# A change to a kernel

A Trainium2 kernel in raw Bass. Each change is traced through the code before it is run; then its result is given, and at the end why.

## The inputs

From the reference program:

~~~python
D_MODEL = 2048
BATCH = 1
SEQ = 256
DEPTH = 1
MIX_WIDTH = D_MODEL
POOL_WIDTH = MIX_WIDTH // 2
POOL_WINDOWS = (2, 4, 8, 16)
POOL_GROUP = POOL_WIDTH // len(POOL_WINDOWS)
FOX_WIDTH = MIX_WIDTH - POOL_WIDTH
FOX_HEADS = 8
FOX_HEAD_DIM = FOX_WIDTH // FOX_HEADS
Q_BLOCK = 128
IN_COLS = POOL_WIDTH + 3 * FOX_WIDTH + FOX_HEADS
N_MEM = 256
XATTN_HEADS = 4
XATTN_HEAD_DIM = D_MODEL // XATTN_HEADS
PEER_HEADS = 8
PEER_KEYS = 128
PEER_EXPERTS = PEER_KEYS * PEER_KEYS
PEER_QUERY_DIM = 256
PEER_HALF = PEER_QUERY_DIM // 2
PEER_TOPK = 16
PEER_TOKEN_CHUNK = 128
EPS = 1e-6
kernel_name = "hymba_pool_fox_peer_layer"
_drawn_inputs = setup_inputs
def setup_inputs(seed: int = 0) -> dict:
    key = jax.random.key(seed)
    ks = jax.random.split(key, 24)
    n = jax.random.normal
    D = D_MODEL
    f32 = jnp.float32
    return {
        "x": n(ks[0], (BATCH, SEQ, D), f32),
        "mem": n(ks[1], (BATCH, N_MEM, D), f32),
        "mix_norm": 1.0 + 0.05 * n(ks[2], (DEPTH, D), f32),
        "w_in": n(ks[3], (DEPTH, D, IN_COLS), f32) * D ** -0.5,
        "b_forget": 3.0 + 0.1 * n(ks[4], (DEPTH, FOX_HEADS), f32),
        "pool_w": n(ks[5], (DEPTH, len(POOL_WINDOWS), POOL_GROUP, POOL_GROUP), f32) * POOL_GROUP ** -0.5,
        "pool_scale": 1.0 + 0.1 * n(ks[6], (DEPTH, POOL_WIDTH), f32),
        "w_out": n(ks[7], (DEPTH, MIX_WIDTH, D), f32) * MIX_WIDTH ** -0.5,
        "xattn_norm": 1.0 + 0.05 * n(ks[8], (DEPTH, D), f32),
        "mem_norm": 1.0 + 0.05 * n(ks[9], (DEPTH, D), f32),
        "xattn_wq": n(ks[10], (DEPTH, D, D), f32) * D ** -0.5,
        "xattn_wk": n(ks[11], (DEPTH, D, D), f32) * D ** -0.5,
        "xattn_wv": n(ks[12], (DEPTH, D, D), f32) * D ** -0.5,
        "xattn_wo": n(ks[13], (DEPTH, D, D), f32) * D ** -0.5,
        "peer_norm": 1.0 + 0.05 * n(ks[14], (DEPTH, D), f32),
        "peer_wq": n(ks[15], (DEPTH, D, PEER_HEADS * PEER_QUERY_DIM), f32) * D ** -0.5,
        "peer_sub_keys": n(ks[16], (DEPTH, PEER_HEADS, 2, PEER_KEYS, PEER_HALF), f32) * PEER_HALF ** -0.5,
        "peer_u": n(ks[17], (DEPTH, PEER_EXPERTS, D), f32) * D ** -0.5,
        "peer_v": n(ks[18], (DEPTH, PEER_EXPERTS, D), f32) * 0.3,
        "final_norm": 1.0 + 0.05 * n(ks[19], (D,), f32),
    }
def setup_inputs(seed=0):
    import zlib
    import numpy as np
    out = dict(_drawn_inputs(seed))
    spreads = {}
    factors = {'b_forget': 24.424, 'xattn_norm': 5.683, 'mem_norm': 4.429, 'peer_norm': 6.705}
    for name, (base, spread) in spreads.items():
        noise = np.random.default_rng([zlib.crc32(name.encode()), seed]).standard_normal(out[name].shape)
        drawn = base * np.exp(spread * noise) if base else spread * noise
        out[name] = __import__('jax').numpy.asarray(drawn.astype(out[name].dtype))
    for name, factor in factors.items():
        out[name] = (out[name] * factor).astype(out[name].dtype)
    return out
~~~

## The kernel

This version passes the check below. Parts that the changes do not touch are left out, as marked.

~~~python
import concourse.bass as bass
from concourse import mybir
from contextlib import ExitStack
class Steps:
    def __init__(self, engine, semaphore, passed=None):
        self.engine, self.semaphore, self.passed, self.n = engine, semaphore, passed, 0
    def __call__(self, instruction, apart=False):
        instruction.then_inc(self.semaphore, 1)
        self.n, self.steps = self.n + 1, self.steps + 1
        self.engine.wait_ge(self.semaphore, self.n)
        if apart:
            self.engine.sem_inc(self.passed, 1)
# ... lines 13 to 23 left out
):
    F32, F32R, BF16, U32 = mybir.dt.float32, mybir.dt.float32r, mybir.dt.bfloat16, mybir.dt.uint32
    ALU, ACT, AX = mybir.AluOpType, mybir.ActivationFunctionType, mybir.AxisListType
    P = 128
    S, D = x.shape[1], x.shape[2]
    TT = S // P
    KT = D // P
    PW = pool_scale.shape[1]
    FH = b_forget.shape[1]
    FD = (D - PW) // FH
# ... lines 34 to 36 left out
    XT = D // XH // P
    XSCALE, FSCALE = float(D // XH) ** -0.5, float(FD) ** -0.5
    PH = peer_sub_keys.shape[1]
    KEYS = peer_sub_keys.shape[3]
    TOP = 16
    EPS = 1e-6
    LOW, MASKED = -3.0e38, -1.0e30
    assert TT == 2 and FD == P and XT == 4 and KEYS == P and S == mem.shape[1]
    CW, KC = 512, 2
# ... lines 46 to 48 left out
    CT = CW // P
# ... lines 50 to 52 left out
    for name, cols in (("in", PW + 3 * (D - PW)), ("k", D), ("v", D), ("out", D), ("q", D), ("o", D), ("peer", D)):
        ITEMS[name] = (at, cols // CW)
        at += cols // CW
    LAST = at - 1
    T_IN = (PW + 2 * (D - PW)) // CW
# ... lines 58 to 61 left out
    KB = 1024
    at_h, at_t1, at_t2 = base, base + 16 * KB, base + 48 * KB
    at_k, at_v, at_f = base + 80 * KB, base + 96 * KB, base + 120 * KB
    at_raw, at_split, at_small = base + 140 * KB, base + 156 * KB, base + 188 * KB
    small = [at_small]
    def put(name, shape, dt, offset=None):
        size = 4 if dt != BF16 else 2
        for n in shape[1:]:
            size *= n
        if offset is None:
            offset, small[0] = small[0], small[0] + (size + 31) // 32 * 32
        return nc.alloc_sbuf_tensor_at(name, shape, dt, offset=offset)
    h = put("h", [P, TT, D], F32, at_h)
    t1_hi, t1_lo = put("t1_hi", [P, KT, S], F32R, at_t1), put("t1_lo", [P, KT, S], F32R, at_t1 + 16 * KB)
    t2_hi, t2_lo = put("t2_hi", [P, KT, S], F32R, at_t2), put("t2_lo", [P, KT, S], F32R, at_t2 + 16 * KB)
    raw = put("raw", [P, RING, KC, CW], F32, at_raw)
    SLOTS = 3 * RING
    praw = put("praw", [P, SLOTS, KC, CW], F32, at_raw)
    t2f = put("t2f", [P, KT, S], F32, at_t2)
    w_hi = put("w_hi", [P, RING, KC, CW], F32R, at_split)
    w_lo = put("w_lo", [P, RING, KC, CW], F32R, at_split + 16 * KB)
    poolw = put("poolw", [P, len(WINDOWS), GT, GT * P], F32, at_t2)
    inv = put("inv", [P, len(WINDOWS), S], F32, at_t2 + 8 * KB)
    diff = put("diff", [P, len(WINDOWS) * GT, S], F32, at_t2 + 12 * KB)
    sel = put("sel", [FH, FH, P], F32, at_t2 + 20 * KB)
    sel_r = put("sel_r", [FH, FH, P], F32R, at_t2 + 24 * KB)
    cum = put("cum", [FH, S], F32, at_t2 + 28 * KB)
    cum_hi = put("cum_hi", [FH, S], F32R, at_t2 + 29 * KB)
    cum_lo = put("cum_lo", [FH, S], F32R, at_t2 + 30 * KB)
    wf = put("wf", [P, KT, FH], F32, at_t2 + 31 * KB)
    wf_hi = put("wf_hi", [P, KT, P], F32R, at_f)
    wf_lo = put("wf_lo", [P, KT, P], F32R, at_f + 8 * KB)
    normed = put("normed", [P, TT, D], F32, at_k)
    memk = put("memk", [P, KT, S], F32, at_k)
    hn = put("hn", [P, TT, D], F32, at_k)
    foxT = put("foxT", [P, PW // P + 2 * FH, S], F32, at_v)
    memv = put("memv", [P, TT, D], F32, at_v)
    peer_gain = put("peer_gain", [P, D], F32, at_v)
    scores = put("scores", [P, TT, PH * 2 * KEYS], F32, at_v)
    skT = put("skT", [P, PH * 2, KEYS], F32, at_v + 16 * KB)
    foxv = put("foxv", [P, TT, FH * P], F32, at_f)
    foxs = put("foxs", [P, FH, 3 * P], F32, at_f + 8 * KB)
    pad = 16
    winA = put("winA", [P, GT, pad + S], F32, at_f + 8 * KB)
    winB = put("winB", [P, GT, pad + S], F32, at_f + 8 * KB + 2304)
    fz, fa, fe, fones = (put(n, [FH, S], F32, at_f + (16 + k) * KB) for k, n in enumerate(("fz", "fa", "fe", "fones")))
    hs = put("hs", [P, 2, TT, CW], F32, at_f)
    qs = put("qs", [P, 2, XT, S], F32, at_f)
    xp = put("xp", [P, XH, TT, S], F32, at_f + 8 * KB)
    xpT = put("xpT", [P, 2, TT, S], F32, at_f)
# ... lines 112 to 118 stand in the diff
    BATCHES = P // WB
    HS = TOP * PH
    v_parts = (put("v_low", [P, 2, D], F32, at_t2 + 16 * KB), put("v_high", [P, 2, D], F32, at_split + 16 * KB),
               put("v_more", [P, 2, D], F32, at_k), put("v_last", [P, 1, D], F32, at_f))
    u_parts = (u_ring, put("u_mid", [P, 2, D], F32, at_t2), put("u_high", [P, 1, D], F32, at_f))
    VS = 4
# ... lines 125 to 136 stand in the diff
    junk = put("junk", [P, 2, CW], BF16)
    NG = 4 * KT + PW // P
    gain_rows = put("gain_rows", [NG, P], F32)
    gains = put("gains", [P, NG], F32)
    G_MIX, G_MEM, G_X, G_PEER, G_POOL = 0, KT, 2 * KT, 3 * KT, 4 * KT
    bf = put("bf", [FH, 1], F32)
    warm = put("warm", [P, 1], F32)
    sq = put("sq", [P, TT, 4], F32)
    ss = put("ss", [P, TT], F32)
    rt = put("rt", [P, TT], F32)
    rstd = put("rstd", [P, TT], F32)
# ... lines 148 to 153 left out
    lists = put("lists", [P, 3, TT, HS], F32, small[0] - 3 * KB)
# ... lines 155 to 158 left out
    cur = put("cur", [P, 2, KEYS], F32, at_f + 8 * KB)
    rest = put("rest", [P, 2, KEYS], F32, at_f + 9 * KB)
    top = put("top", [P, 2, TOP], F32)
    top_at = put("top_at", [P, 2, TOP], U32)
    cand = put("cand", [P, TOP, TOP], F32, at_f + 10 * KB)
    cand_rest = put("cand_rest", [P, TOP, TOP], F32, at_f + 11 * KB)
# ... lines 165 to 167 left out
    hot = put("hot", [P, 2, TOP, TOP], F32, at_f + 12 * KB)
# ... lines 169 to 180 left out
    diag = put("diag", [P, 4, P], F32, at_f + 14 * KB)
# ... lines 182 to 185 left out
    with ExitStack() as ctx:
        acc = ctx.enter_context(nc.psum_tensor("acc", [P, 2, 2, CW], F32))
        misc = ctx.enter_context(nc.psum_tensor("misc", [P, 4, CW], F32))
# ... lines 189 to 191 left out
        sk_landed, pgain_landed, fgain_landed, out_landed = sem("sk_landed"), sem("pgain_landed"), sem("fgain_landed"), sem("out_landed")
# ... lines 193 to 213 left out
        late_landed = [sem(f"late_landed{s}") for s in range(V2S)]
# ... lines 215 to 217 left out
        dot_done, gelu_done, wts_ready, diag_ready, v_used = sem("dot_done"), sem("gelu_done"), sem("wts_ready"), sem("diag_ready"), sem("v_used")
        y_gained, y_rstd = sem("y_gained"), sem("y_rstd")
        y_done, y_added, y_squared, y_var, y_root, y_ready = sem("y_done"), sem("y_added"), sem("y_squared"), sem("y_var"), sem("y_root"), sem("y_ready")
        dve_step, act_step, pool_step, passed = sem("dve_step"), sem("act_step"), sem("pool_step"), sem("passed")
        x_squared, table_ready, zero_ready, v_added, y_scaled = sem("x_squared"), sem("table_ready"), sem("zero_ready"), sem("v_added"), sem("y_scaled")
# ... lines 223 to 226 left out
        HW = CW // 2
        WKC = KC * CW // HW
        FIRST = ITEMS["peer"][0]
        def head_chunk(slot, kt, col, width):
            at = kt * HW + col
            return slot[:, at // CW, at % CW:at % CW + width]
# ... lines 233 to 238 left out
        TILE0 = PH * TOP
        def v_slot(i):
            return v_parts[i // 2][:, i % 2, :]
# ... lines 242 to 250 left out
        def last_dot(slot):
            return max(n for n in range(GROUPS * TOP) if u_index(n) == slot)
        def scatters(p):
            if p < PH:
                return range(0)
            if p >= GROUPS - WHOLE:
                return range(BATCHES + 8 * (p - GROUPS + WHOLE), BATCHES + 8 * (p - GROUPS + WHOLE + 1))
            return range(min(3 * (p - PH), BATCHES), min(3 * (p - PH) + 3, BATCHES))
        def u_turn(n):
            if n < 2 * TOP:
# ... lines 261 to 268 stand in the diff
            if p < 2:
                return range(0)
            return range(8 * (p - 2), 8 * (p - 1)) if p < PH else range(48 + 10 * (p - PH), 58 + 10 * (p - PH))
        def score_batch(b):
            return (b * HW, HW) if b < 2 else ((b - 1) * CW, CW)
        @block.sync
        def _(sp):
            def item(n, w, i, first=False, chunks=range(CH)):
                for j in chunks:
                    if not (first and j < RING):
                        sp.wait_ge((lo_even, lo_odd)[j % 2], n * HALF + (j // 2 - 1))
                    sp.dma_start(raw[:, j % RING, :, :],
                                 w[:, j * KC:(j + 1) * KC, bass.ts(i, CW)]).then_inc(raw_landed[j % RING], 16)
            for t in range(TT):
                sp.dma_start(h[:, t, :], x[0, t * P:(t + 1) * P, :]).then_inc(x_landed[t], 16)
            n0, _ = ITEMS["in"]
            item(n0, w_in_r, 0, first=True, chunks=range(1))
            for v, r in ((mix_norm, G_MIX), (mem_norm, G_MEM), (xattn_norm, G_X), (peer_norm, G_PEER), (pool_scale, G_POOL)):
                v2 = v.rearrange("o (k p) -> (o k) p", p=P)
                sp.dma_start(gain_rows[r:r + v2.shape[0], :], v2).then_inc(small_landed, 16)
            item(n0, w_in_r, 0, first=True, chunks=range(1, CH))
            item(1, w_in_r, 1)
            sp.dma_start(wf[:, :, :], w_in_r[:, :, PW + 3 * FH * P:]).then_inc(gate_landed, 16)
            sp.dma_start(bf[:, :], b_forget.rearrange("o f -> f o")).then_inc(gate_landed, 16)
            item(2, w_in_r, 2)
            sp.dma_start(poolw[:, :, :, :], pool_w[0].rearrange("g (c p) d -> p g c d", p=P)).then_inc(pool_landed, 16)
            item(3, w_in_r, 3)
            sp.wait_ge(tr_ready, PAIRS)
            for t in range(TT):
                sp.dma_start(normed[:, t, :], mem[0, t * P:(t + 1) * P, :]).then_inc(mem_landed, 16)
            with sp.Fori(4, ITEMS["in"][1]) as i:
                item(i, w_in_r, i)
            for name, w in (("k", w_k_r), ("v", w_v_r), ("out", w_out_r), ("q", w_q_r)):
                n0, items = ITEMS[name]
                with sp.Fori(0, items) as i:
# ... lines 304 to 306 left out
            sp.wait_ge(xpT_done, XH)
            sp.dma_start(skraw[:, :, :], peer_sub_keys[0].rearrange("h c k d -> k (h c) d")).then_inc(sk_landed, 16)
            item(n0, w_o_r, 0, chunks=range(HALF, CH))
            sp.wait_ge(xo_done, 2 * XH)
            sp.dma_start(peer_gain[:, :], peer_norm[0:1, :].to_broadcast([P, D])).then_inc(pgain_landed, 16)
            with sp.Fori(1, items) as i:
                item(i + n0, w_o_r, i)
            n0, items = ITEMS["peer"]
            for c in range(PC):
                i, j, u = c // CH, c % CH, c % SLOTS
                if c < RING:
                    sp.wait_ge((lo_even, lo_odd)[u % 2], n0 * HALF + (u // 2 - 1))
                elif c < SLOTS:
                    sp.wait_ge(chunk_used, n0 * CH - HALF + (u % RING + 1))
                else:
                    sp.wait_ge(peer_used, c - SLOTS + 1)
                if i == 0:
                    kt = j % HALF * WKC
                    sp.dma_start(praw[:, u, :, :].rearrange("p k (a c) -> p (k a) c", c=HW),
                                 w_peer_r[:, kt:kt + WKC, j // HALF * HW:(j // HALF + 1) * HW]).then_inc(peer_landed[u], 16)
                else:
                    sp.dma_start(praw[:, u, :, :], w_peer_r[:, j * KC:(j + 1) * KC, i * CW:(i + 1) * CW]).then_inc(peer_landed[u], 16)
            for t in range(DENSE):
                if t < 3:
                    sp.wait_ge(dot_done, last_dot(t) + 1)
                else:
                    sp.wait_ge(tile_used, t - 2)
                sp.dma_start(u_ring[:, t % 3, :], v_rows[(FROM + t) * KEYS:(FROM + t + 1) * KEYS, :]).then_inc(tile_landed[t % 3], 16)
                if t == 8:
                    sp.wait_ge(dot_done, GROUPS * TOP)
                    sp.dma_start(final_gain[:, :], final_norm.rearrange("(o d) -> o d", o=1).to_broadcast([P, D])).then_inc(fgain_landed, 16)
            for c in range(TT):
# ... lines 339 to 345 stand in the diff
            step = Steps(pool, pool_step)
            step(nc.gpsimd.memset(ident[:, :], 0.0))
            nc.gpsimd.affine_select(out=ident[:, :], in_=ident[:, :], compare_op=ALU.not_equal, fill=1.0,
                                    base=0, pattern=[[-1, P]], channel_multiplier=1).then_inc(consts, 1)
            def low_parts(n, half, chunks=None):
                for j in chunks or range(half * HALF, half * HALF + HALF, 2):
                    pool.wait_ge(hi_done, n * CH + (j + 1))
                    nc.gpsimd.tensor_tensor(w_lo[:, j % RING, :, :], raw[:, j % RING, :, :],
                                            w_hi[:, j % RING, :, :].bitcast(F32), ALU.subtract).then_inc(lo_even, 1)
# ... lines 355 to 388 left out
            def gather_v(n, slot, landed):
                last = FROM * KEYS - 1 if n // TOP < GROUPS - WHOLE else KEYS * KEYS - 1
                nc.gpsimd.indirect_dma_start(
                    out=v_slot(slot), out_offset=None, in_=v_rows,
# ... lines 393 to 398 left out
            for p in range(1, GROUPS):
                pool.wait_ge(routed, p + 1)
                share = v_share(p)
                for k in range(TOP):
                    gather_u(p, k)
                    for n in share[k * len(share) // TOP:(k + 1) * len(share) // TOP]:
                        if n >= VS:
                            pool.wait_ge(v_used, n - VS + 1)
                        elif n == 2:
                            pool.wait_ge(peer_used, PC - CH)
# ... lines 409 to 415 stand in the diff
                    pool.wait_ge(v_used, TILE0 - VS + m + 1)
                else:
                    pool.wait_ge(dot_done, GROUPS * TOP)
                gather_v(TILE0 + m, m % V2S, late_landed[m % V2S])
        @block.scalar
        def _(act):
            def high_parts(n, half, first=False, chunks=None):
                for j in chunks or range(half * HALF, half * HALF + HALF):
                    act.wait_ge(raw_landed[j % RING], n * (2 * 16) + 16 * (j // RING + 1))
                    if not first:
                        act.wait_ge(chunk_used, n * CH + (j - RING + 1))
                    nc.scalar.activation(w_hi[:, j % RING, :, :], raw[:, j % RING, :, :], ACT.Copy).then_inc(hi_done, 1)
# ... lines 428 to 435 left out
            def pair_hi(pair, bank, hi, kt, gain):
                act.wait_ge(tr_ready, pair + 1)
                for kk in range(2):
                    ins = nc.scalar.activation(hi[:, bass.ds(kt + kk, 1), :], misc[:, bank, kk * S:(kk + 1) * S], ACT.Copy,
                                               scale=gains[:, bass.ds(kt + (gain + kk), 1)])
# ... lines 441 to 446 left out
            nc.scalar.activation(normed[:, 1, D // 2:], h[:, 1, D // 2:], ACT.Square, accum_out=sq[:, 1, 1:2]).then_inc(x_squared, 1)
# ... lines 448 to 450 left out
            nc.scalar.activation(normed[:, 1, 0:D // 2], h[:, 1, 0:D // 2], ACT.Copy, scale=rstd[:, 1:2]).then_inc(normed_ready[1], 1)
            high_parts(0, 0, first=True, chunks=range(1))
            act.wait_ge(gains_ready, 1)
            for p in range(PAIRS):
                pair_hi(PAIR0["x"] + p, p % 4, t1_hi, 2 * p, G_MIX)
                if p == 0:
                    nc.scalar.activation(normed[:, 1, D // 2:], h[:, 1, D // 2:], ACT.Copy, scale=rstd[:, 1:2]).then_inc(normed_ready[1], 1)
# ... lines 458 to 468 left out
            nc.scalar.activation(wf_hi[:, :, 0:FH], wf[:, :, :], ACT.Copy).then_inc(wf_hi_done, 1)
# ... lines 470 to 473 left out
            nc.scalar.activation(fe[:, :], fa[:, :], ACT.Exp, scale=-1.0).then_inc(act_step, 1)
# ... lines 475 to 477 left out
            for i in range(4):
                square_sums(lambda t: normed[:, t, i * CW:(i + 1) * CW], i, i, fresh=i == 0)
# ... lines 480 to 483 left out
            nc.scalar.activation(normed[:, 1, :], normed[:, 1, :], ACT.Copy, scale=rstd[:, 1:2]).then_inc(normed_ready[1], 1)
            high_parts(T_IN + 1, 1)
            high_parts(T_IN + 2, 0)
            for g in range(len(WINDOWS)):
                act.wait_ge(poolT_done, g + 1)
                for dt in range(GT):
                    col = G_POOL + g * GT + dt
                    ins = nc.scalar.activation(t1_hi[:, g * GT + dt, :], misc[:, g, dt * S:(dt + 1) * S], ACT.Copy,
                                               scale=gains[:, col:col + 1])
                ins.then_inc(tr_hi, 1)
            for p in range(PAIRS):
                act.wait_ge(tr_ready, PAIR0["mem"] + p + 1)
                for kk in range(2):
                    ins = nc.scalar.activation(t2_hi[:, 2 * p + kk, :], misc[:, p % 4, kk * S:(kk + 1) * S], ACT.Copy,
                                               scale=gains[:, G_MEM + 2 * p + kk:G_MEM + 2 * p + kk + 1])
# ... lines 499 to 503 left out
            for f in range(FH):
                if f == FH // 2:
                    high_parts(n0 + 1, 1)
                for t in range(TT):
                    part = foxs[:, f, t * P:(2 * t + 1) * P]
                    nc.scalar.activation(part, part, ACT.Exp, bias=fneg[:, f, t:t + 1], scale=FSCALE,
# ... lines 510 to 513 left out
            def fox_hi(f):
                act.wait_ge(fo_done, f + 1)
                nc.scalar.activation(t1_hi[:, PW // P + f, :], misc[:, 2 + f % 2, 0:S], ACT.Copy).then_inc(fo_hi, 1)
# ... lines 517 to 528 left out
            def residual_items(name, hi, gain, pair0, squares0):
                n0, items = ITEMS[name]
                for i in range(items):
# ... lines 532 to 537 left out
                    nc.scalar.activation(h[:, :, i * CW:(i + 1) * CW], hs[:, i % 2, :, :], ACT.Copy).then_inc(h_copied, 1)
                    square_sums(lambda t: hs[:, i % 2, t, :], i, i + squares0)
            def x_exps(i):
                q = i % 2
                for t in range(TT):
                    act.wait_ge(xneg_ready, i * TT + t + 1)
                    nc.scalar.activation(xp[:, i, t, :], misc[:, 2 * q + t, 0:S], ACT.Exp, bias=xneg[:, q, t:t + 1],
                                         scale=xfac[:, t:t + 1], accum_out=xsum[:, q, t:t + 1]).then_inc(xexp_done, 1)
# ... lines 546 to 556 left out
            for u in range(2 * XH):
                act.wait_ge(xo_done, u + 1)
                nc.scalar.activation(t1_hi[:, 2 * u:2 * u + 2, :], xo_bank(u).rearrange("p (a s) -> p a s", a=2),
                                     ACT.Copy).then_inc(xo_hi, 1)
# ... lines 561 to 563 left out
            root(4)
            def gate_exp(g):
                act.wait_ge(nbest_ready, g + 1)
                nc.scalar.activation(exps[:, :], best[:, :], ACT.Exp, bias=neg_best[:, 0:1],
                                     accum_out=exp_sum[:, 0:1]).then_inc(gexp_done, 1)
            def diagonals(ns):
                for n in ns:
                    act.wait_ge(wts_ready, n // TOP + 1)
                    if n >= 4:
                        act.wait_ge(v_used, n - 3)
# ... lines 574 to 580 stand in the diff
            def weights_T(b):
                c, t = b // BATCHES, b % BATCHES * WB
                act.wait_ge(wT_done, b + 1)
                nc.scalar.activation(wT[c][:, :, t:t + WB], acc[:, 0, b % 2, 0:WB * DENSE].rearrange("p (t x) -> p x t", x=DENSE),
                                     ACT.Copy).then_inc(wT_copied, 1)
            def gelu(g, q, c):
                act.wait_ge(dots_summed, g + 1)
                nc.scalar.activation(acts[:, q, :], dot_sums[:, q, :], ACT.Gelu, scale=rstd[:, c:c + 1]).then_inc(gelu_done, 1)
            def period(p):
# ... lines 590 to 595 left out
                        weights_T(b)
                gelu(p, p % 2, p // PH)
            def finish(c):
                for i in range(4):
                    act.wait_ge(y_added, 4 * c + i + 1)
                    if c or i >= 2:
                        act.wait_ge(y_squared, 4 * c + i - 1)
                    nc.scalar.activation(junk[:, i % 2, :], y_sum[:, c, i * CW:(i + 1) * CW], ACT.Square,
                                         accum_out=sq[:, c, i:i + 1]).then_inc(y_squared, 1)
# ... lines 605 to 611 stand in the diff
                    act.wait_ge(ps_done, TT * i)
                if i == 0:
                    nc.scalar.activation(pq[:, 0, CT // 2:, :], acc[:, 1, 0, :].rearrange("p (c s) -> p c s", s=S), ACT.Copy).then_inc(acc_free, 1)
                    return
                nc.scalar.activation(pq[:, i % 2, :, :], acc[:, (i + 1) % 2, :, :].rearrange("p b (c s) -> p (b c) s", s=S),
                                     ACT.Copy).then_inc(acc_free, 1)
            def peer_scores(b):
                at, width = score_batch(b)
                act.wait_ge(rstd_ready, 4)
                for t in range(TT):
                    act.wait_ge(ps_done, b * TT + t + 1)
                    ins = nc.scalar.activation(scores[:, t, at:at + width], misc[:, 2 * (b % 2) + t, 0:width], ACT.Copy, scale=rstd[:, t:t + 1])
                ins.then_inc(scores_ready, 1)
            act.wait_ge(peer_used, HALF)
            nc.scalar.activation(pq[:, 0, 0:2, P:S], acc[:, 0, 1, 0:2 * P].rearrange("p (c s) -> p c s", s=P), ACT.Copy).then_inc(head_read, 1)
# ... lines 627 to 629 left out
            nc.scalar.activation(scores[:, 1, at:at + width], misc[:, 1, 0:width], ACT.Copy, scale=rstd[:, 1:2]).then_inc(second_scores, 1)
# ... lines 631 to 636 left out
            evacuate_queries(2)
            peer_scores(3)
            gelu(0, 0, 0)
            evacuate_queries(items - 1)
            peer_scores(items)
            gate_exp(2)
            gelu(1, 1, 0)
            gate_exp(3)
            for p in range(2, GROUPS):
# ... lines 646 to 655 stand in the diff
            step = Steps(dve, dve_step, passed=passed)
            def low_parts(n, half, chunks=None):
                for j in chunks or range(half * HALF + 1, half * HALF + HALF, 2):
                    dve.wait_ge(hi_done, n * CH + (j + 1))
                    nc.vector.tensor_tensor(w_lo[:, j % RING, :, :], raw[:, j % RING, :, :],
                                            w_hi[:, j % RING, :, :].bitcast(F32), ALU.subtract).then_inc(lo_odd, 1)
            def reciprocal_root(k, sums):
                if sums is not None:
                    dve.wait_ge(squares, sums)
                    step(nc.vector.tensor_reduce(ss[:, :], sq[:, :, :], AX.X, ALU.add))
                nc.vector.tensor_scalar(ss[:, :], ss[:, :], 1.0 / D, EPS, ALU.mult, ALU.add).then_inc(var_ready, 1)
                dve.wait_ge(root_ready, k)
                nc.vector.reciprocal(rstd[:, :], rt[:, :]).then_inc(rstd_ready, 1)
                dve.wait_ge(rstd_ready, k)
            def pair_lo(done, count, bank, hi, lo, kt, gain):
                dve.wait_ge(done, count)
                for kk in range(2):
                    ins = nc.vector.scalar_tensor_tensor(
                        lo[:, bass.ds(kt + kk, 1), :], misc[:, bank:bank + 1, kk * S:(kk + 1) * S],
                        gains[:, bass.ds(kt + (gain + kk), 1)], hi[:, bass.ds(kt + kk, 1), :].bitcast(F32),
                        ALU.mult, ALU.subtract)
# ... lines 677 to 691 left out
            step(nc.vector.tensor_tensor_reduce(out=normed[:, 1, 0:D // 2], in0=h[:, 1, 0:D // 2], in1=h[:, 1, 0:D // 2], scale=1.0, scalar=0.0,
                                                op0=ALU.mult, op1=ALU.add, accum_out=sq[:, 1, 0:1]))
# ... lines 694 to 696 left out
            for half in range(2):
                cols = slice(half * D // 2, (half + 1) * D // 2)
                nc.vector.tensor_scalar(normed[:, 0, cols], h[:, 0, cols], rstd[:, 0:1], None, ALU.mult).then_inc(normed_ready[0], 1)
# ... lines 700 to 729 left out
            nc.vector.scalar_tensor_tensor(fa[:, :], fz[:, :], -1.0, fz[:, :], ALU.mult, ALU.max).then_inc(fa_ready, 1)
            dve.wait_ge(fa_ready, 1)
            step(nc.vector.tensor_scalar(fz[:, :], fz[:, :], 0.0, None, ALU.min))
            def window_diff(g):
# ... lines 734 to 741 left out
                step(nc.vector.tensor_tensor(b[:, :, pad:], a[:, :, pad:], row, ALU.mult))
# ... lines 743 to 753 left out
            nc.vector.tensor_scalar(normed[:, 0, :], normed[:, 0, :], rstd[:, 0:1], None, ALU.mult).then_inc(normed_ready[0], 1)
            low_parts(T_IN + 1, 0, chunks=(1,))
            evacuate(T_IN, 0, foxv[:, :, 0:CW])
# ... lines 757 to 760 left out
            step(nc.vector.tensor_tensor_scan(fa[:, :], fones[:, :], fz[:, :], 0.0, ALU.mult, ALU.add))
            step(nc.vector.tensor_scalar(cum[:, :], fa[:, :], -1.0 / FSCALE, None, ALU.mult))
# ... lines 763 to 769 left out
            evacuate(T_IN + 1, 1, foxv[:, :, CW:2 * CW])
            low_parts(T_IN + 2, 0, chunks=(3,))
            dve.wait_ge(consts, 6)
            for f in range(FH):
                for t in range(TT):
                    u = f * TT + t
                    dve.wait_ge(qk_done, u + 1)
                    nc.vector.tensor_tensor_reduce(
                        out=foxs[:, f, t * P:(2 * t + 1) * P], in0=misc[:, u % 4, 0:(t + 1) * P], in1=mask[:, (1 - t) * P:2 * P],
                        scale=1.0, scalar=LOW, op0=ALU.add, op1=ALU.max, accum_out=fmax[:, f, t:t + 1]).then_inc(qk_read, 1)
            dve.wait_ge(qk_read, FH * TT)
            nc.vector.tensor_scalar(fneg[:, :, :], fmax[:, :, :], -FSCALE, None, ALU.mult).then_inc(fneg_ready, 1)
            for g in range(len(WINDOWS)):
                dve.wait_ge(tr_hi, PAIRS + g + 1)
                for dt in range(GT):
                    col = G_POOL + g * GT + dt
                    ins = nc.vector.scalar_tensor_tensor(
                        t1_lo[:, g * GT + dt, :], misc[:, g, dt * S:(dt + 1) * S], gains[:, col:col + 1],
                        t1_hi[:, g * GT + dt, :].bitcast(F32), ALU.mult, ALU.subtract)
# ... lines 789 to 802 left out
            for f in range(FH):
                for t in range(TT):
                    part = foxs[:, f, t * P:(2 * t + 1) * P]
                    ins = nc.vector.tensor_scalar(part, part, frec[:, f, t:t + 1], None, ALU.mult)
# ... lines 807 to 830 left out
            with dve.Fori(0, items // 2) as b:
                for q in range(2):
# ... lines 833 to 835 left out
                    evacuate(i + n0, q, memv[:, :, bass.ds(i * CW, CW)])
# ... lines 837 to 840 left out
            def residual_items(name, hi, lo, gain, pair0):
                n0, items = ITEMS[name]
                for i in range(items):
# ... lines 844 to 853 left out
                    nc.vector.tensor_tensor(hs[:, i % 2, :, :], acc[:, i % 2, :, :], h[:, :, i * CW:(i + 1) * CW],
# ... lines 855 to 857 left out
                    if name == "o":
                        dve.wait_ge(pgain_landed, 16)
                        dve.wait_ge(acc_free, n0 + i + 3)
                        step(nc.vector.tensor_tensor(hn[:, :, i * CW:(i + 1) * CW], hs[:, i % 2, :, :],
                                                     peer_gain[:, i * CW:(i + 1) * CW].unsqueeze(1).to_broadcast([P, TT, CW]), ALU.mult))
            def x_max(i):
                q = i % 2
                for t in range(TT):
                    dve.wait_ge(xs_done, i * TT + t + 1)
                    step(nc.vector.tensor_reduce(xmax[:, q, t:t + 1], misc[:, 2 * q + t, 0:S], AX.X, ALU.max))
                    nc.vector.tensor_scalar(xneg[:, q, t:t + 1], xmax[:, q, t:t + 1], xfac[:, t:t + 1], -1.0,
                                            ALU.mult, ALU.mult).then_inc(xneg_ready, 1)
            def x_norm(i):
                q = i % 2
                for t in range(TT):
                    dve.wait_ge(xexp_done, i * TT + t + 1)
                    step(nc.vector.reciprocal(xrec[:, q, t:t + 1], xsum[:, q, t:t + 1]))
                    nc.vector.tensor_scalar(xp[:, i, t, :], xp[:, i, t, :], xrec[:, q, t:t + 1], None,
                                            ALU.mult).then_inc(xp_ready, 1)
            residual_items("out", t2_hi, t2_lo, G_X, PAIR0["h1"])
            n0, items = ITEMS["q"]
            for i in range(items):
# ... lines 880 to 883 left out
                else:
                    turn_lo(PAIR0["h1"], ITEMS["out"][1] - 1, t2_hi, t2_lo, G_X)
                    reciprocal_root(3, 2 * 4 * TT)
                    step(nc.vector.tensor_scalar(xfac[:, :], rstd[:, :], XSCALE, None, ALU.mult))
# ... lines 888 to 914 left out
            nc.vector.tensor_scalar(scores[:, 0, at:at + width], misc[:, 0, 0:width], rstd[:, 0:1], None, ALU.mult).then_inc(first_scores, 1)
# ... lines 916 to 936 left out
            def route_experts(g):
                c = g // PH
                nc.vector.tensor_scalar(neg_best[:, :], best[:, 0:1], -1.0, None, ALU.mult).then_inc(nbest_ready, 1)
# ... lines 940 to 944 left out
                step(nc.vector.tensor_tensor(hot[:, :, :, :], hot[:, :, :, :],
                                             top_at[:, :, :].unsqueeze(2).to_broadcast([P, 2, TOP, TOP]), ALU.mult))
                at = slice(g % PH * TOP, (g % PH + 1) * TOP)
                step(nc.vector.tensor_reduce(lists[:, 0:2, c, at], hot[:, :, :, :], AX.X, ALU.add))
                nc.vector.scalar_tensor_tensor(idx[:, g, :], lists[:, 0, c, at], float(KEYS), lists[:, 1, c, at],
                                               ALU.mult, ALU.add).then_inc(routed, 1)
            def gates(g):
                dve.wait_ge(gexp_done, g + 1)
                step(nc.vector.reciprocal(exp_rec[:, :], exp_sum[:, :]))
                step(nc.vector.tensor_scalar(gate[:, g % 4, :], exps[:, :], exp_rec[:, 0:1], None, ALU.mult))
# ... lines 955 to 957 left out
            def weights(g):
                c, at = g // PH, slice(g % PH * TOP, (g % PH + 1) * TOP)
                dve.wait_ge(gelu_done, g + 1)
                step(nc.vector.tensor_tensor(lists[:, 2, c, at], acts[:, g % 2, :], gate[:, g % 4, :], ALU.mult))
                nc.vector.scalar_tensor_tensor(low_wts[:, g, :], lists[:, 0, c, at], float(FROM if g < GROUPS - WHOLE else KEYS), lists[:, 2, c, at],
                                               ALU.is_lt, ALU.mult).then_inc(wts_ready, 1)
            def take_lists(c):
                dve.wait_ge(lists_done, c + 1)
                rows = HS if c == 0 else HS - WHOLE * TOP
                step(nc.vector.tensor_copy(listsT[0:rows, :, :].rearrange("p a t -> p (a t)"), acc[0:rows, 1, 0, 0:3 * P]))
            def one_hots(b):
                t, q, rows = b % BATCHES * WB, b % 2, HS if b < BATCHES else HS - WHOLE * TOP
                if b >= 2:
                    dve.wait_ge(wT_done, b - 1)
                nc.vector.tensor_tensor(hotA[0:rows, q, :, :], listsT[0:rows, 1, t:t + WB].unsqueeze(2).to_broadcast([rows, WB, KEYS]),
                                        keys[0:rows, :].unsqueeze(1).to_broadcast([rows, WB, KEYS]), ALU.is_equal)
                step(nc.vector.tensor_tensor(hotB[0:rows, q, :, :], listsT[0:rows, 0, t:t + WB].unsqueeze(2).to_broadcast([rows, WB, DENSE]),
                                             keys[0:rows, FROM:].unsqueeze(1).to_broadcast([rows, WB, DENSE]), ALU.is_equal))
                nc.vector.tensor_tensor(hotB[0:rows, q, :, :], hotB[0:rows, q, :, :],
                                        listsT[0:rows, 2, t:t + WB].unsqueeze(2).to_broadcast([rows, WB, DENSE]),
                                        ALU.mult).then_inc(hot_ready, 1)
            def dot_products(g, q, c, ks, first=False):
                for k in ks:
# ... lines 981 to 984 left out
                    nc.vector.tensor_tensor_reduce(out=product[:, 0:D // 2], in0=u_slot(n)[:, 0:D // 2], in1=hn[:, c, 0:D // 2], scale=1.0, scalar=0.0,
                                                   op0=ALU.mult, op1=ALU.add, accum_out=dots[:, q, 0, k:k + 1])
                    nc.vector.tensor_tensor_reduce(out=product[:, D // 2:], in0=u_slot(n)[:, D // 2:], in1=hn[:, c, D // 2:], scale=1.0, scalar=0.0,
                                                   op0=ALU.mult, op1=ALU.add, accum_out=dots[:, q, 1, k:k + 1]).then_inc(dot_done, 1)
# ... lines 989 to 1010 left out
            def add_values(m):
                dve.wait_ge(late_landed[m % V2S], 16 * (m // V2S + 1))
                if m:
                    dve.wait_ge(v_added, added_before(m))
                nc.vector.scalar_tensor_tensor(y_sum[:, 1, :], v_slot(m % V2S), low_wts[:, PH + m // TOP, m % TOP:m % TOP + 1],
                                               (y_sum if m else h)[:, 1, :], ALU.mult, ALU.add).then_inc(v_added, 1)
            def finish(c):
                dve.wait_ge(y_done, c + 1)
                for i in range(4):
                    cols = slice(i * CW, (i + 1) * CW)
                    if c == 0:
                        ins = nc.vector.tensor_tensor(y_sum[:, c, cols], misc[:, i, :], h[:, c, cols], ALU.add)
                    else:
                        ins = nc.vector.tensor_tensor(y_sum[:, c, cols], acc[:, i // 2, i % 2, :], y_sum[:, c, cols], ALU.add)
# ... lines 1025 to 1038 stand in the diff
                route_pairs(g)
                route_experts(g)
            route(0)
            dot_products(0, 0, 0, range(0, 4), first=True)
            gates(0)
            dot_products(0, 0, 0, range(4, 8))
            dve.wait_ge(scores_ready, 1)
            route(1)
            dot_products(0, 0, 0, range(8, TOP))
            sum_dots(0, 0)
            gates(1)
            dot_products(1, 1, 0, range(0, 8))
            weights(0)
            dot_products(1, 1, 0, range(8, AHEAD))
            dve.wait_ge(scores_ready, 2)
            route(2)
            gates(2)
            dot_products(1, 1, 0, range(AHEAD, TOP))
            sum_dots(1, 1)
            route(3)
            gates(3)
            for g in range(2, GROUPS):
# ... lines 1061 to 1070 stand in the diff
            def chunk_ready(n, j):
                pe.wait_ge((lo_even, lo_odd)[j % 2], n * HALF + (j // 2 + 1))
            def products(n, q, hi, lo, turned, between={}, ready=None):
                pe.wait_ge(acc_free, n + 1)
                for j in range(CH):
                    if ready is not None:
                        pe.wait_ge(ready[0], ready[1] + j + 1)
                    chunk_ready(n, j)
                    s = j % RING
                    for kk in range(KC):
# ... lines 1081 to 1273 left out
            def head_chunks(bank, half, j, cols):
                u, width = half * HALF + j, cols.stop - cols.start
                for kk in range(WKC):
                    kt = j * WKC + kk
                    for ct in range(2):
                        ins = nc.tensor.matmul(bank[:, ct * width:(ct + 1) * width], head_chunk(praw[:, u], kk, ct * P, P),
                                               t2f[:, kt, cols], start=kt == 0 and ct == 0,
# ... lines 1281 to 1322 left out
            query_item(2, HALF - 1)
            query_item(3, HALF - 1)
            p_scores(4)
            pe.wait_ge(scores_ready, items)
            low = [misc[:, n, :] for n in range(4)]
            high = [acc[:, n // 2, n % 2, :] for n in range(4)]
            def take_values(n):
                pe.wait_ge(v_landed[n % VS], 16 * (n // VS + 1))
                pe.wait_ge(diag_ready, n + 1)
                for i, o in enumerate(low):
# ... lines 1333 to 1344 stand in the diff
                    pe.wait_ge(wT_copied, BATCHES)
                rows = HS if c == 0 else HS - WHOLE * TOP
                for a in range(3):
                    ins = nc.tensor.transpose(acc[0:rows, 1, 0, a * P:(a + 1) * P], lists[:, a, c, 0:rows], ident[:, :])
                ins.then_inc(lists_done, 1)
            def scatter_weights(b):
                rows = HS if b < BATCHES else HS - WHOLE * TOP
                pe.wait_ge(hot_ready, b + 1)
                if b >= 2:
                    pe.wait_ge(wT_copied, b - 1)
                for t in range(WB):
                    ins = nc.tensor.matmul(acc[:, 0, b % 2, t * DENSE:(t + 1) * DENSE], hotA[0:rows, b % 2, t, :], hotB[0:rows, b % 2, t, :],
                                           start=True, stop=True)
# ... lines 1358 to 1364 stand in the diff
            for p in range(2, GROUPS):
                share, turns = v_share(p), scatters(p)
                if p == PH:
                    turn_lists(0)
                if p == GROUPS - WHOLE:
                    turn_lists(1)
                for i in range(10):
                    for n in share[i:i + 1]:
                        take_values(n)
                    for b in turns[i * len(turns) // 10:(i + 1) * len(turns) // 10]:
                        scatter_weights(b)
            pe.wait_ge(wT_copied, 2 * BATCHES)
            for t in range(DENSE):
                pe.wait_ge(tile_landed[t % 3], 16 * (t // 3 + 1))
# ... lines 1379 to 1390 stand in the diff
def kernel(**inputs):
    import numpy as _np
    import concourse.bacc as _bacc
    from concourse import mybir as _mybir
    from concourse.bass_utils import run_bass_kernel_spmd as _run
    nc = _bacc.Bacc("TRN2", target_bir_lowering=False, num_devices=1)
    arrays, args = {}, []
    for name in _INS:
        a = _np.ascontiguousarray(inputs[name])
# ... lines 1400 to 1407 left out
~~~

## The check

Each version is built for the chip and then run in the instruction-level simulator with its race detector on. The run must end, and the outputs must be finite and agree with the reference within bounds. A version can fail by a data race, a semaphore race, a deadlock, NaN or inf, wrong values, a read of memory that it has not written, or a refusal by the build. The simulator fills memory that was never written with NaN and refuses most reads of bytes that still belong to an earlier tile. The race detector takes semaphore waits and drains, with what follows from them, as order. Queue order serves between TensorE's matmuls and transposes, except in the row-tile case below; on another engine it does not order a compute instruction's write after an earlier compute instruction's read, whatever the distance. It also counts as data races, when nothing orders them, two engines on one PSUM bank and 32-partition quadrant, reads included; two matmuls from different row tiles of one tiling mode into one bank and quadrant; and two Pool instructions in which different Q7 cores both read or both write the same 16 partitions, the cores being counted from each operand's start partition. A wait on an engine's compute instruction covers its earlier compute instructions. Most reads of SBUF or PSUM bytes last written under another tensor's name are refused, padding included.

## Change 1, to the kernel above

~~~diff
--- before.py
+++ after.py
@@ -112,7 +112,7 @@
     skraw = put("skraw", [P, PH * 2, P], F32, at_f + 8 * KB)
     pq = put("pq", [P, 2, CT, S], F32, at_f)
     u_ring = put("u_ring", [P, 4, D], F32, at_t1)
-    DENSE = 40
+    DENSE = 48
     WHOLE = 2
     FROM = KEYS - DENSE
     WB = 8
@@ -125,12 +125,12 @@
     V2S = 7
     wT = (put("wT0", [P, DENSE, P], F32, at_raw), put("wT1", [P, DENSE, P], F32, at_v))
     final_gain = put("final_gain", [P, D], F32, at_t1 + 24 * KB)
-    hotB = put("hotB", [P, 2, WB, DENSE], F32, at_raw + 20 * KB)
-    listsT = put("listsT", [P, 3, P], F32, at_raw + 22 * KB + 512)
+    hotB = put("hotB", [P, 2, WB, DENSE], F32)
+    listsT = put("listsT", [P, 3, P], F32)
     hotA = put("hotA", [P, 2, WB, P], F32, at_raw + 24 * KB)
     product = put("product", [P, D], BF16, at_f + 16 * KB)
     y_sum = put("y_sum", [P, TT, D], F32, at_t2)
-    y_out = put("y_out", [P, TT, D], F32, at_t2 + 16 * KB)
+    y_out = put("y_out", [P, TT, D], F32, at_raw + 16 * KB)
     ident = put("ident", [P, P], F32)
     mask = put("mask", [P, 2 * P], F32)
     zeros = put("zeros", [P, CW], BF16)
@@ -261,8 +261,11 @@
                 return n // 4 + 1
             turn = (n - 2 * TOP) // 7 + 1
             return turn if (n - 2 * TOP) % 7 >= 4 else turn + 2 * TOP // 4
+        LATE = TILE0 - TOP
         def by_pe(m):
-            return m % 16 == 11
+            return m >= LATE and m % 2 == 1
+        def late_turn(m):
+            return TILE0 + (m - LATE) // 2
         def added_before(m):
             return sum(not by_pe(i) for i in range(m))
         def v_share(p):
@@ -339,7 +342,7 @@
                 for half in range(2):
                     sp.wait_ge((y_scaled, y_ready)[half], c + 1)
                     cols = slice(half * D // 2, (half + 1) * D // 2)
-                    sp.dma_start(out[0, c * P:(c + 1) * P, cols], y_out[:, c, cols]).then_inc(out_landed, 16)
+                    sp.dma_start(out[0, c * P:(c + 1) * P, cols], y_out[:, 1 - c, cols]).then_inc(out_landed, 16)
             sp.wait_ge(out_landed, 16 * 2 * TT)
         @block.gpsimd
         def _(pool):
@@ -409,7 +412,7 @@
                         gather_v(n, n % VS, v_landed[n % VS])
             for m in range(TILE0):
                 if m >= V2S and by_pe(m - V2S):
-                    pool.wait_ge(v_used, TILE0 + (m - V2S) // 16 + 1)
+                    pool.wait_ge(v_used, late_turn(m - V2S) + 1)
                 elif m >= V2S:
                     pool.wait_ge(v_added, added_before(m - V2S + 1))
                 elif m < VS:
@@ -574,7 +577,7 @@
                     nc.scalar.activation(diag[:, n % 4, :], ident[:, :], ACT.Copy,
                                          scale=low_wts[:, n // TOP, n % TOP:n % TOP + 1]).then_inc(diag_ready, 1)
             def late_diagonal(m):
-                n = TILE0 + m // 16
+                n = late_turn(m)
                 act.wait_ge(v_used, n - 3)
                 nc.scalar.activation(diag[:, n % 4, :], ident[:, :], ACT.Copy,
                                      scale=low_wts[:, PH + m // TOP, m % TOP:m % TOP + 1]).then_inc(diag_ready, 1)
@@ -605,7 +608,7 @@
                 act.wait_ge(y_var, c + 1)
                 nc.scalar.activation(rt[:, c:c + 1], ss[:, c:c + 1], ACT.Sqrt).then_inc(y_root, 1)
                 act.wait_ge(y_rstd, c + 1)
-                nc.scalar.activation(y_out[:, c, 0:D // 2], y_out[:, c, 0:D // 2], ACT.Copy, scale=rstd[:, c:c + 1]).then_inc(y_scaled, 1)
+                nc.scalar.activation(y_out[:, 1 - c, 0:D // 2], y_out[:, 1 - c, 0:D // 2], ACT.Copy, scale=rstd[:, c:c + 1]).then_inc(y_scaled, 1)
             def evacuate_queries(i):
                 act.wait_ge(peer_used, i * CH + CH)
                 if i >= 2:
@@ -646,10 +649,10 @@
                 period(p)
             nc.scalar.activation(warm[:, :], zeros[:, 0:1], ACT.Sqrt).then_inc(table_ready, 1)
             act.wait_ge(wts_ready, GROUPS)
-            for m in range(TILE0):
-                if by_pe(m):
-                    late_diagonal(m)
-            finish(0)
+            for m in range(LATE + 1, TILE0, 2):
+                if m == LATE + 5:
+                    finish(0)
+                late_diagonal(m)
             finish(1)
         @block.vector
         def _(dve):
@@ -1025,14 +1028,14 @@
                     ins.then_inc(y_added, 1)
                 dve.wait_ge(fgain_landed, 16)
                 dve.wait_ge(y_added, 4 * c + 4)
-                step(nc.vector.tensor_tensor(y_out[:, c, 0:D // 2], y_sum[:, c, 0:D // 2], final_gain[:, 0:D // 2], ALU.mult))
+                step(nc.vector.tensor_tensor(y_out[:, 1 - c, 0:D // 2], y_sum[:, c, 0:D // 2], final_gain[:, 0:D // 2], ALU.mult))
                 dve.wait_ge(y_squared, 4 * (c + 1))
                 step(nc.vector.tensor_reduce(ss[:, c:c + 1], sq[:, c, :], AX.X, ALU.add))
                 nc.vector.tensor_scalar(ss[:, c:c + 1], ss[:, c:c + 1], 1.0 / D, EPS, ALU.mult, ALU.add).then_inc(y_var, 1)
                 dve.wait_ge(y_root, c + 1)
                 nc.vector.reciprocal(rstd[:, c:c + 1], rt[:, c:c + 1]).then_inc(y_rstd, 1)
                 dve.wait_ge(y_rstd, c + 1)
-                nc.vector.scalar_tensor_tensor(y_out[:, c, D // 2:D], y_sum[:, c, D // 2:D], rstd[:, c:c + 1], final_gain[:, D // 2:D],
+                nc.vector.scalar_tensor_tensor(y_out[:, 1 - c, D // 2:D], y_sum[:, c, D // 2:D], rstd[:, c:c + 1], final_gain[:, D // 2:D],
                                                ALU.mult, ALU.mult).then_inc(y_ready, 1)
             def route(g):
                 route_keys(g)
@@ -1061,10 +1064,11 @@
                 period(g)
             weights(GROUPS - 1)
             for m in range(TILE0):
+                if m == LATE:
+                    finish(0)
                 if not by_pe(m):
                     add_values(m)
             dve.wait_ge(v_added, added_before(TILE0))
-            finish(0)
             finish(1)
         @block.tensor
         def _(pe):
@@ -1333,12 +1337,12 @@
                     ins = nc.tensor.matmul(o, diag[:, n % 4, :], v_slot(n % VS)[:, i * CW:(i + 1) * CW], start=False, stop=False)
                 ins.then_inc(v_used, 1)
             def take_late(m):
-                n = TILE0 + m // 16
+                n = late_turn(m)
                 pe.wait_ge(late_landed[m % V2S], 16 * (m // V2S + 1))
                 pe.wait_ge(diag_ready, n + 1)
                 for i, o in enumerate(high):
-                    ins = nc.tensor.matmul(o, diag[:, n % 4, :], v_slot(m % V2S)[:, i * CW:(i + 1) * CW], start=False, stop=False)
-                ins.then_inc(v_used, 1)
+                    ins = nc.tensor.matmul(o, diag[:, n % 4, :], v_slot(m % V2S)[:, i * CW:(i + 1) * CW], start=False, stop=m == TILE0 - 1)
+                return ins
             def turn_lists(c):
                 pe.wait_ge(wts_ready, PH if c == 0 else GROUPS - WHOLE)
                 if c:
@@ -1358,7 +1362,7 @@
                 ins.then_inc(wT_done, 1)
             def dense_tile(t, c):
                 for i, o in enumerate((low, high)[c]):
-                    ins = nc.tensor.matmul(o, wT[c][:, t, :], u_ring[:, t % 3, i * CW:(i + 1) * CW], start=c == 1 and t == 0, stop=t == DENSE - 1)
+                    ins = nc.tensor.matmul(o, wT[c][:, t, :], u_ring[:, t % 3, i * CW:(i + 1) * CW], start=c == 1 and t == 0, stop=c == 0 and t == DENSE - 1)
                 return ins
             for o in low:
                 nc.tensor.matmul(o, zeros[:, 0:P], zeros[:, :], start=True, stop=False)
@@ -1379,12 +1383,12 @@
                 ins = dense_tile(t, 0)
                 if t < DENSE - 3:
                     dense_tile(t, 1).then_inc(tile_used, 1)
-                if t % 5 == 3:
-                    take_late(16 * (t // 5) + 11)
             ins.then_inc(y_done, 1)
             for t in range(DENSE - 3, DENSE):
-                ins = dense_tile(t, 1)
-            ins.then_inc(y_done, 1)
+                dense_tile(t, 1)
+            for m in range(LATE + 1, TILE0 - 1, 2):
+                take_late(m).then_inc(v_used, 1)
+            take_late(TILE0 - 1).then_inc(y_done, 1)
 _INS = ['x', 'mem', 'mix_norm', 'w_in', 'b_forget', 'pool_w', 'pool_scale', 'w_out', 'xattn_norm', 'mem_norm', 'xattn_wq',
         'xattn_wk', 'xattn_wv', 'xattn_wo', 'peer_norm', 'peer_wq', 'peer_sub_keys', 'peer_u', 'peer_v', 'final_norm']
 _OUTS = [((1, 256, 2048), 'float32')]
~~~

### Trace

1. Hunks in order.
 - `DENSE` 40 to 48: `FROM` becomes 80, `wT` grows to 24 KiB each, and `hotB` and the tile loops grow.
 - `hotB` and `listsT` move into the small area. `y_out` moves to `at_raw + 16 * KB`.
 - `by_pe` now takes odd m from `LATE` = 112. `late_turn` gives the diag and `v_used` turn.
 - SP stores from `y_out[:, 1 - c]`.
 - Pool's slot wait uses `late_turn`. `late_diagonal` does too.
 - ACT and DVE use the swapped half of `y_out`, and `finish(0)` now runs among the late values.
 - PE runs all `take_late` after the dense tiles; the stop flags move, and the last one increments `y_done`.

2. Bytes around `at_raw`. `wT0` is 48*128*4 = 24576 B, so it covers +0 to +24 KiB. `hotA` is 2*8*128*4 = 8 KiB at +24 to +32 KiB. `v_high` sits at `at_split + 16 * KB` = +32 KiB. The old `hotB` at +20 KiB and `listsT` at +22.5 KiB would lie inside `wT0`; both were moved. `wT1` fills `at_v` to +24 KiB, which is exactly `at_f`. Its extra 4 KiB lies over `skT`, whose first part the old `wT1` already covered; `scores_ready` reaches `items` on PE before any scatter, so the key products are finished. Unprinted `put` lines could name other offsets there.

3. Small area. `hotB` takes 3072 B and `listsT` 1536 B, together 4608 B. `lists` is placed at `small[0] - 3 * KB`. Would it now cover `listsT`? After `listsT` come `ident` 512, `mask` 1024, `zeros` 1024, `junk` 2048, `gain_rows` 512 and `gains` 288, already 5408 B. So the last 3 KiB hold the same tensors as before, only shifted. The total cannot be formed, since several `put` lines and `base` are left out.

4. `y_out`, 16 KiB, covers +16 to +32 KiB. Half 1 is exactly `hotA`; half 0 is `wT0` tiles 32 to 47. `finish(0)` writes half 1 after `dve.wait_ge(y_done, c + 1)`. That first increment hangs on `dense_tile(47, 0)`, since t = 47 is not below 45 and `ins` stays that matmul. The Trainium skill's TensorE page says matmuls complete in program order, so every scatter read of `hotA` and every read of `wT0` is over. `finish(1)` writes half 0 later still. The old position, `v_low`, is still receiving gathers during `finish(0)`; the move avoids that.

5. Do all users of `y_out` agree on the half? The DVE multiply, the ACT in-place scale, the DVE second half and the SP store all use `1 - c`. ACT scales after `y_rstd`, which follows the `step` that wrote the first half. SP waits `y_scaled` or `y_ready` at c+1. Each byte is written before it is read.

6. Dense scatter shapes. `acc[:, 0, b % 2, 0:WB * DENSE]` is 384 fp32 columns, inside one bank of 512. `keys[0:rows, FROM:]` has 48 columns, matching `hotB`. `low_wts` is cut at `FROM` = 80, the gather bound is `FROM * KEYS - 1`, and SP loads rows from `(FROM + t) * KEYS`, so gathered and dense experts still split without gap or overlap. Groups 14 and 15 use `KEYS` and are left out of the scatter by `WHOLE`.

7. Tile ring. SP at t = 3 waits `tile_used` 1; at t = 20, 18; at t = 47, 45. PE increments for t < 45, so 45 in all. Tiles 45, 46, 47 stay in slots 0, 1, 2 and are read again by the tail loop. Nothing reloads them. `final_gain` at +24 KiB of `at_t1` is slot 3, which the tiles do not use.

8. Late turns. By-PE m are 113, 115, ..., 127: eight, with turns 128 to 135. `take_values` gives `v_used` 128. `take_late(113)` raises it to 129, and 125 to 135; 127 raises `y_done` instead. The largest waits: pool m = 126 has m-7 = 119, turn 131, wait 132; ACT m = 127 has n = 135, wait 132. Both are reachable.

9. Slot reuse. Pool at m = 7 waits `added_before(1)` = 1. At m = 119 the previous user of slot 0 is 112, and `added_before(113)` = 113 is met by DVE's add of 112. At m = 120, slot 1, the user is 113, wait 129. At m = 121, user 114, `added_before(115)` = 114. At m = 127, user 120, `added_before(121)` = 117. Each wait names the actual consumer. `late_landed[m % 7]` at 113 needs 16*17, at 120 16*18; gather 120 starts only after PE has consumed 113, so no two transfers share one semaphore in flight.

10. Can the new order lock? ACT issues diagonals 113 and 115 (waits 125 and 126), then at m = 117 `finish(0)`. DVE reaches `finish(0)` after add 111, which needs gather 111, whose wait is `added_before(105)`. `finish(0)` needs `y_done` 1, which PE raises before any `take_late`; that needs tiles from SP, whose t = 8 wait on `dot_done` concerns finished dots. DVE and ACT exchange `y_added`, `y_squared`, `y_var`, `y_root`, `y_rstd` in matching order. After that ACT gives diagonals 117 on, and PE's `take_late(117)` waits for 131. Diagonal 121, n = 132, waits for 129, from `take_late(113)`, already possible. No engine waits on something behind its own position.

11. PSUM. `low` is `misc`, `high` is `acc`. While DVE reads `misc` in `finish(0)`, PE writes only `acc` banks. From the dense tiles on, `dense_tile(0, 1)` alone uses start on `acc`; the tail and `take_late` accumulate. The stop flag has moved to m = 127, and DVE reads `acc` only after `y_done` 2. The PSUM page states that `last_mm` has no observable effect, so values do not depend on it.

12. Early `finish(0)` against other shared buffers. `y_sum[:, 0]` lies at `at_t2`, over the first `u_mid` slot. DVE's own dot reads came earlier, and the `v_added` waits in `add_values` cover them. `ss`, `rt`, `rstd` use column 0; the late adds use none of them. `junk` is written by ACT after `wts_ready` reaches `GROUPS`, so any `lists` use it may alias, including the transposes that precede the scatter, is over by the time `y_added` arrives. `y_sum[:, 1]` keeps its chain: add 114 waits `added_before(114)` = 113, and `added_before(128)` = 120 precedes `finish(1)`.

13. Diag reuse. n = 128 writes slot 0 after `v_used` 125, meaning n = 124 was read; n = 131 waits 128; n = 135 waits 132, so turn 131 was read. The weight column is group 15, entries 1, 3, ..., 15, and DVE takes the even ones, so each value is added once.

14. No fault was found. The riskiest new access is DVE's write of `y_out[:, 1]` over `hotA` while late work continues; `dve.wait_ge(y_done, c + 1)` with the increment on `dense_tile(47, 0)` closes it. The remaining doubt is the unprinted allocations: the small area's total and anything in the newly covered end of `at_v`. The forecast is a pass.

Verdict before the run: it passes the check (chance of passing: 84 in 100).

### Result

The version passed the check. It also gave the right result on a Trainium2 chip.

## Why change 1 passed

A near version read memory that it had not written, or went out of bounds:

~~~text
RuntimeError: Attempt to read data for sbuf tensor v_low_93 (id: 50) accessed memory that's potentially conflicting with
  - y_out_107 (line 73, 
~~~

From that version to this one:

~~~diff
--- before.py
+++ after.py
@@ -131,5 +131,5 @@
     product = put("product", [P, D], BF16, at_f + 16 * KB)
     y_sum = put("y_sum", [P, TT, D], F32, at_t2)
-    y_out = put("y_out", [P, TT, D], F32, at_t2 + 16 * KB)
+    y_out = put("y_out", [P, TT, D], F32, at_raw + 16 * KB)
     ident = put("ident", [P, P], F32)
     mask = put("mask", [P, 2 * P], F32)
@@ -343,5 +343,5 @@
                     sp.wait_ge((y_scaled, y_ready)[half], c + 1)
                     cols = slice(half * D // 2, (half + 1) * D // 2)
-                    sp.dma_start(out[0, c * P:(c + 1) * P, cols], y_out[:, c, cols]).then_inc(out_landed, 16)
+                    sp.dma_start(out[0, c * P:(c + 1) * P, cols], y_out[:, 1 - c, cols]).then_inc(out_landed, 16)
             sp.wait_ge(out_landed, 16 * 2 * TT)
         @block.gpsimd
@@ -609,5 +609,5 @@
                 nc.scalar.activation(rt[:, c:c + 1], ss[:, c:c + 1], ACT.Sqrt).then_inc(y_root, 1)
                 act.wait_ge(y_rstd, c + 1)
-                nc.scalar.activation(y_out[:, c, 0:D // 2], y_out[:, c, 0:D // 2], ACT.Copy, scale=rstd[:, c:c + 1]).then_inc(y_scaled, 1)
+                nc.scalar.activation(y_out[:, 1 - c, 0:D // 2], y_out[:, 1 - c, 0:D // 2], ACT.Copy, scale=rstd[:, c:c + 1]).then_inc(y_scaled, 1)
             def evacuate_queries(i):
                 act.wait_ge(peer_used, i * CH + CH)
@@ -1029,5 +1029,5 @@
                 dve.wait_ge(fgain_landed, 16)
                 dve.wait_ge(y_added, 4 * c + 4)
-                step(nc.vector.tensor_tensor(y_out[:, c, 0:D // 2], y_sum[:, c, 0:D // 2], final_gain[:, 0:D // 2], ALU.mult))
+                step(nc.vector.tensor_tensor(y_out[:, 1 - c, 0:D // 2], y_sum[:, c, 0:D // 2], final_gain[:, 0:D // 2], ALU.mult))
                 dve.wait_ge(y_squared, 4 * (c + 1))
                 step(nc.vector.tensor_reduce(ss[:, c:c + 1], sq[:, c, :], AX.X, ALU.add))
@@ -1036,5 +1036,5 @@
                 nc.vector.reciprocal(rstd[:, c:c + 1], rt[:, c:c + 1]).then_inc(y_rstd, 1)
                 dve.wait_ge(y_rstd, c + 1)
-                nc.vector.scalar_tensor_tensor(y_out[:, c, D // 2:D], y_sum[:, c, D // 2:D], rstd[:, c:c + 1], final_gain[:, D // 2:D],
+                nc.vector.scalar_tensor_tensor(y_out[:, 1 - c, D // 2:D], y_sum[:, c, D // 2:D], rstd[:, c:c + 1], final_gain[:, D // 2:D],
                                                ALU.mult, ALU.mult).then_inc(y_ready, 1)
             def route(g):
~~~

The riskiest place is `y_out` once `finish(0)` runs before the late values are consumed. In the near version `y_out` stood at `at_t2 + 16 * KB`, the start of `v_low`, whose two rows are late slots 0 and 1. There `finish(0)` wrote `y_out[:, 0]`, which lies over slot 0, while slot 0 still had to be read: m = 112 and 126 by DVE, and m = 119 by PE. Slot 1 lies under row 1, which only `finish(1)` wrote. The message names `v_low` and `y_out`: bytes written under the one name were read under the other. It does not name the instruction; a late-value read on DVE or PE is likely.

In this version `y_out` sits at `at_raw + 16 * KB`, where no late slot lies. Row 1 covers `hotA`, row 0 the last 8 KiB of `wT0`. Their readers are TensorE scatters and dense tiles; `dve.wait_ge(y_done, c + 1)` follows `dense_tile(47, 0)`, the last reader of `wT0`, and TensorE completes matmuls in program order (the Trainium skill's TensorE page). The `1 - c` index puts chunk 0 over `hotA`; since `wT0` is also finished at that point, the wait alone covers either row.

The deciding rule, that most reads of SBUF or PSUM bytes last written under another tensor's name are refused, comes from the check and the message.

The trace in hindsight. The forecast was right. Step 4 decided it: it named the overlap with `v_low` and the `y_done` wait that frees `wT0` and `hotA`. Step 9 holds: "gather 120 starts only after PE has consumed 113" is true, and its 16*17 and 16*18 recount correctly. Step 10 says diagonals 113 and 115 have "waits 125 and 126": n - 3 gives 125 and 126, so correct. Steps 2, 3 and 12 rested on left-out allocations and on aliases of `junk`; the pass settles for the simulator that no placement there clashes, and the separate chip run gave the right result.

To carry over. When a final stage is moved ahead of remaining gathers, check every buffer it writes against the slots those gathers still fill, and check that the wait before it covers the last reader of whatever lies at the new address.
